# A change to a kernel

A Trainium2 kernel in Tile. Each change is traced through the code before it is run; then its result is given, and at the end why.

## The reference

~~~python
import numpy as np
def setup_inputs():
    m, k, n = 4096, 4096, 4096
    return {
        "a": np.random.randn(m, k).astype(np.float32),
        "b": np.random.randn(k, n).astype(np.float32),
    }
def reference(a: np.ndarray, b: np.ndarray) -> np.ndarray:
    x = np.matmul(a, b)
    return 0.5 * x * (1 + np.tanh(np.sqrt(2 / np.pi) * (x + 0.044715 * x**3)))
import ml_dtypes as _ml_dtypes
import numpy as _np
_setup_inputs, _reference = setup_inputs, reference
def setup_inputs():
    def given(v):
        return v.astype(_np.float32) if getattr(v, "dtype", None) == _np.float64 else v
    return {name: given(v) for name, v in _setup_inputs().items()}
def reference(**inputs):
    out = _reference(**inputs)
    one = not isinstance(out, (tuple, list))
    got = [_np.asarray(v).astype(t) for v, t in zip([out] if one else out, ['float32'])]
    return got[0] if one else tuple(got)
import numpy as _np_drawn
_drawn = setup_inputs
def setup_inputs():
    _np_drawn.random.seed(234168313)
    return _drawn()
~~~

## The kernel

This version passes the check below. Parts that the changes do not touch are left out, as marked.

~~~python
from contextlib import ExitStack
import concourse.bass as bass
import concourse.tile as tile
from concourse import mybir
from concourse._compat import with_exitstack
F32 = mybir.dt.float32
F16 = mybir.dt.float16
BF16 = mybir.dt.bfloat16
U32 = mybir.dt.uint32
I32 = mybir.dt.int32
ACT = mybir.ActivationFunctionType
ALU = mybir.AluOpType
AX = mybir.AxisListType
P = 128
Q = 32
NC = 512
# ... lines 17 to 19 left out
RT = 4
TM = RT * P
# ... lines 22 to 32 left out
QPH = 4
PLAIN = [
# ... lines 35 to 48 left out
QUARTER_B = {"1": "11", "2": "21", "3": "22"}
MADE = ("5", "6", "7", "4")
RAW = {"P1": "11", "P2": "21", "P3": "22"}
NAMES = ("P1", "P2", "P3", "P4", "P5", "P6", "P7")
BUSY = {"PE": 13.0, "DVE": 15.5, "ACT": 18.0, "POOL": 10.4, "SP": 15.5}
UNDER_WAY = {
# ... lines 55 to 66 stand in the diff
    "full": 0.861, "half": 0.876, "wide": 0.983,
    "sum": 1.19, "sum/2": 0.66, "turn": 1.26, "add": 0.68, "add16": 0.69, "small": 0.35, "stat": 2.2,
    "copy": 0.59, "gelu": 0.63, "zero": 0.33, "wide_copy": 2.0, "part": 0.42, "square": 1.06, "weigh": 0.76,
    "POOL": 0.56, "SP": 0.4,
}
EVERY = {
# ... lines 73 to 114 stand in the diff
    def __init__(self):
        self.ops, self.state, self.now = [], {}, BUSY["PE"]
    def add(self, eng, dur, fn, r=(), w=(), size=0, batch=None, after=(), slack=18.0, weight=1.0, every=None):
        o = Op()
        o.every = dur if every is None else every
        o.weight = weight
        o.n, o.eng, o.dur, o.fn, o.size = len(self.ops), eng, dur, fn, size
        deps = set(after)
        r, w = self.halves(r), self.halves(w)
        for tok in r:
            st = self.state.setdefault(tok, [[], [], None, ()])
            deps.update(st[0])
            st[1].append(o)
        for tok in w:
            st = self.state.setdefault(tok, [[], [], None, ()])
# ... lines 130 to 137 left out
        o.deps, o.succ, o.key = deps, [], self.now + (slack if eng != "PE" else 0.0)
        for d in deps:
            d.succ.append(o)
        o.left, o.ready = len(deps), 0.0
# ... lines 142 to 244 left out
def general_path(tc, a, b, out):
    nc = tc.nc
    M, K = a.shape
    _, N = b.shape
# ... lines 249 to 253 left out
        psum_pool = ctx.enter_context(tc.tile_pool(name="gps", bufs=2, space=bass.MemoryType.PSUM))
# ... lines 255 to 287 left out
):
    nc = tc.nc
    M, K = a.shape
    _, N = b.shape
    MH, KH, NH = M // 2, K // 2, N // 2
    NMB = MH // TM
    NNB = NH // NC
    CH = KH // KC
    NX = TM // Q
    W = 2 * NC
    HC = NC // 2
    CELL = 4 * NC
    pool = ctx.enter_context(tc.tile_pool(name="sb", bufs=1))
    psum_pool = ctx.enter_context(tc.tile_pool(name="psum", bufs=1, space=bass.MemoryType.PSUM))
# ... lines 302 to 306 left out
    a_phys = {
        (s, c): pool.tile([P, NJ // 2, TM * 2], F16, name="aT", tag=f"aT{s}{c}")
        for s in range(4) for c in range(CH)
    }
    b_phys = {
        (s, c): pool.tile([P, NJ, NC], F16, name="bR", tag=f"bR{s}{c}")
        for s in range(4) for c in range(CH)
# ... lines 314 to 321 stand in the diff
        elif x < 24:
            t = sums[(x - 16) // 2]
        else:
            t = stages[(x - 24) // 2].rearrange("p x r -> p (x r)")
        return t[:, (x % 2) * CELL : (x % 2 + 1) * CELL]
# ... lines 327 to 348 left out
    def load_a(quad, c, h=None):
        ih, kh = int(quad[0]) - 1, int(quad[1]) - 1
# ... lines 351 to 373 left out
    def turn_a(quad, c, h=None):
# ... lines 375 to 380 left out
        for x, src in parts:
            transpose(a_slot[quad], c, x, src)
    def transpose(slot, c, x, src):
        dst = a_phys[slot, c].bitcast(U32).rearrange("p jj (mb q) -> p jj mb q", q=Q)
        src = src.bitcast(U32).rearrange("p mb (jj q) -> p jj mb q", q=Q)
        nc.vector.transpose(dst[:, :, x, :], src)
    def load_b(quad, c, h=None):
# ... lines 388 to 390 left out
    def raw_b(nb, quad, slot, c, h=None):
        kh, jh = int(quad[0]) - 1, int(quad[1]) - 1
# ... lines 393 to 399 left out
        lists = [fn(*args) for fn, args in pairs]
# ... lines 401 to 410 left out
        nc.scalar.activation(src, src, ACT.Square, accum_out=dst)
    def weigh_first(quad, c, xs):
        ih, kh = int(quad[0]) - 1, int(quad[1]) - 1
# ... lines 414 to 419 left out
        t = pool.tile([P, 2 * NX], F32, name="rows", tag="rows")
# ... lines 421 to 453 left out
    made, post, banks, waiting, later = {}, {}, {}, [], []
    def make_sums(s, q, only=None, h=None):
        got = []
        for which, o, tag in (("a", PRODUCTS[s][2], "aS"), ("b", PRODUCTS[s][3], "bS")):
# ... lines 458 to 463 left out
            if t is None or h:
# ... lines 465 to 472 left out
                    )
                nc.vector.tensor_tensor(out=x, in0=y, in1=z, op=ALU.add if o[2] > 0 else ALU.subtract)
            got.append(t)
            if tag == only:
                made[tag, s, q] = t
# ... lines 478 to 484 stand in the diff
        for j in range(4):
            nc.tensor.matmul(
                acc, sa[:, j // 2, i * P : (i + 1) * P, j % 2], sb[:, j, :],
                start=start and j == 0, stop=stop and j == 3, skip_group_check=True,
            )
    def warm():
        z = cell(sum_cells[0])
# ... lines 492 to 500 left out
        nc.scalar.copy(out=t, in_=src)
        return t
    def plain(n):
        (quad, oa, ob, by_rows), h = PLAIN[n // 2], n % 2
        seen = [x for x in range(len(PLAIN)) if PLAIN[x][0] == quad]
        sa, sb = a_phys[a_slot[oa], 0], b_phys[b_slot[ob], 0]
# ... lines 507 to 534 left out
        sa, sb = made.pop((s, q))
# ... lines 536 to 541 left out
    def flush():
        for i, ih, jh, y in waiting:
# ... lines 544 to 547 left out
        waiting.clear()
# ... lines 549 to 554 left out
    groups = []
    order = list(range(NNB))
    for mb in range(NMB):
        groups += [(mb, nb) for nb in order]
        order = order[-1:] + order[:-1]
    LAST = len(groups) - 1
    def place(gi, i, ih, jh):
        mb, nb = groups[gi]
        r0 = ih * MH + mb * TM + i * P
        c0 = jh * NH + nb * NC
        return r0, c0
    def emit(gi, i, ih, jh, y, src):
        nc.scalar.activation(y, src, ACT.Gelu_apprx_tanh)
        r0, c0 = place(gi, i, ih, jh)
# ... lines 569 to 571 left out
    def settle(name, i):
        X, Y = banks.get(("X", i)), banks.get(("Y", i))
# ... lines 574 to 599 left out
    before = {}
# ... lines 601 to 619 left out
        for what in whats.split():
# ... lines 621 to 672 left out
    plan = Plan()
    zeros = pool.tile([P, 1], F32, name="zero", tag="zero")
    free_cells, free_small = [], [8, 9, 0, 1, 2, 3, 10, 11, 12, 13, 14]
    def pe(s, i, fn, r, cost="full"):
        return plan.add("PE", COST[cost], fn, r=r, w=[("p", s, i)])
    def dve(cost, fn, r, w, **kw):
        return plan.add("DVE", COST[cost], fn, r=r, w=w, every=EVERY.get(cost), **kw)
    def act(cost, fn, r, w, **kw):
        return plan.add("ACT", COST[cost], fn, r=r, w=w, every=EVERY.get(cost), **kw)
    def dma(queue, dst, src, r, w, what, **kw):
        eng = {"POOL": nc.gpsimd, "SP": nc.sync}[queue]
# ... lines 684 to 690 stand in the diff
    def new_cell():
        return free_cells.pop(0)
    def new_unit():
        got = []
        for _ in range(2):
            pairs = [k for k, x in enumerate(free_cells) if x ^ 1 in free_cells[:k]]
            x = free_cells[pairs[0]] & ~1
            free_cells.remove(x)
# ... lines 699 to 704 stand in the diff
        return small[f][:, :]
    UNIT, PIECE = {}, {}
    def unit(nb, name):
        if (nb, name) not in UNIT:
            t = f"u{nb}{name}"
            UNIT[nb, name] = dram_pool.tile([P, QPH, CELL], F16, name="k_unit", tag=t)
        return UNIT[nb, name]
    def piece(nb, name, p):
        if (nb, name, p) not in PIECE:
# ... lines 714 to 716 left out
    def store_unit(nb, name, q, x, after=()):
# ... lines 718 to 724 left out
    def fetch_piece(nb, name, p):
        x = new_cell()
        if p in QUARTER_B:
            k, w = int(QUARTER_B[p][0]) - 1, int(QUARTER_B[p][1]) - 1
            src = unit(nb, name)[:, 2 * k : 2 * k + 2, :].rearrange("p q (j n) -> p (q j) n", n=NC)
# ... lines 730 to 735 left out
    def a_quarter(src, q):
        if src[0] == "raw":
            t = a_phys[src[1], q // 2].rearrange("p x y -> p (x y)")
            return t[:, (q % 2) * CELL : (q % 2 + 1) * CELL], [("a", src[1], q // 2, h) for h in (0, 1)]
        x = src[1][q]
        return cell(x), [c(x)]
# ... lines 742 to 748 left out
    def combine2(dst, wtok, x, y, op, cost="sum"):
        (xa, xt), (ya, yt) = x, y
        def fn():
            nc.vector.tensor_tensor(out=dst, in0=xa, in1=ya, op=ALU.add if op > 0 else ALU.subtract)
        return dve(cost, fn, [*xt, *yt], wtok)
    def copy_quarter(x, src, q):
        ap, toks = a_quarter(src, q)
        act("wide_copy", lambda: nc.scalar.copy(out=cell(x), in_=ap), toks, [c(x)])
    def block(cells, op, x, y, qs=range(QPH)):
        for q in qs:
            combine2(cell(cells[q]), [c(cells[q])], a_quarter(x, q), a_quarter(y, q), op)
    def inner_sum(op, x, y, t=None):
        t = new_cell() if t is None else t
        combine2(cell(t).rearrange("p (jj m) -> p jj m", jj=NJ // 2), [c(t)], x, y, op)
        return t
    def as_inner(x):
        return cell(x).rearrange("p (jj m) -> p jj m", jj=NJ // 2), [c(x)]
    def quarter_pe(s, i, a_op, b_cell, start):
        ap, at = a_op
        def fn():
            products(bank(s, i), ap, cell(b_cell), start, True, i)
# ... lines 770 to 772 left out
    def quarters(s, a_of, b_of, fresh, done=None, used=None, begun=False):
        def quarter(q):
            a_op, x = a_of(q), b_of(q)
            for i in range(RT):
                if not begun or q:
                    quarter_pe(s, i, a_op, x, fresh and q == 0)
                if q == QPH - 1 and done:
                    done(i)
            if used:
                used(q, x)
        return [lambda q=q: quarter(q) for q in range(QPH)]
    def unsplit(*args):
        run(quarters(*args))
    def run(*lists):
        for row in zip(*lists):
            for fn in row:
                fn()
    class Split:
        pass
    def split(s, a_src, b, bits, base=None, lead=None):
        z = Split()
        z.s, z.a, z.bits, z.sum, z.base = s, a_src, bits, {}, base
        z.first = z.last = True
        if lead is not None:
            z.sum, z.base, z.first, lead.last = lead.sum, lead.base, False, False
        z.b, z.prepare = b
# ... lines 799 to 805 stand in the diff
        if p == "6" and z.base:
            ap, at = a_inner(z.a, "21")
        else:
            ap, at = a_inner(z.a, QUARTER_A[p]) if p in QUARTER_A else as_inner(z.sum[p])
        sa = ap.rearrange("p jj (m e) -> p jj m e", e=2)
        rhs, btok, release = z.b(p)
        for r in range(2):
            i = 2 * h + r
            def fn(i=i, r=r):
# ... lines 815 to 821 stand in the diff
            pe(s, i, fn, [*at, *btok], "wide" if p == "1" and z.bits else "half")
        release()
        if p in z.sum and p != "6" and z.last:
            free_cells.append(z.sum.pop(p))
# ... lines 826 to 838 stand in the diff
        if k == 1:
            if z.first and z.base == "made":
                z.sum["5"] = inner_sum(1, x21, x11)
            elif z.first:
                z.sum["5"] = inner_sum(1, x21, x22)
# ... lines 844 to 858 stand in the diff
                    z.sum["3"] = inner_sum(-1, x12, x21, x5)
                else:
                    z.sum["6"] = inner_sum(-1, as_inner(x5), x11, x5)
# ... lines 862 to 869 stand in the diff
            if z.last and not z.base:
                x6 = z.sum.pop("6")
                z.sum["3"] = inner_sum(-1, x12, as_inner(x6), x6)
            j2 = new_small()
# ... lines 874 to 884 stand in the diff
            part_pe(z, "3")
            part_pe(z, "4")
    def stages_of(z, done=None):
        def one(k):
            stage(z, k)
            if k == 4 and done:
                for i in range(RT):
                    done(i)
        return [lambda k=k: one(k) for k in (1, 2, 3, 4)]
    def fetched(nb, name):
        def of(p):
            x = fetch_piece(nb, name, p)
            t = cell(x).rearrange("p (j n) -> p j n", n=HC)
            def rhs(j, wide):
                return cell(x)[:, :NC] if wide else t[:, j, :]
            return rhs, [c(x)], lambda: free_cells.append(x)
# ... lines 901 to 903 left out
    def made_here(unit_cells, release=lambda p: None, ends=lambda: None):
        def quarter(kw):
# ... lines 906 to 918 left out
        def of(p):
            t, toks = quarter(at[p])
            if p == "1":
                toks = toks + quarter("12")[1]
            full = wide_of(unit_cells[2 * (int(at[p][0]) - 1)])
            def rhs(j, wide):
                return full[:, j, :] if wide else t[:, j, :]
            return rhs, toks, (lambda: release(p))
# ... lines 927 to 938 left out
        got = {}
# ... lines 940 to 960 left out
        def of(p):
            if p in got:
                t, toks = t_of(p)
                return (lambda j, wide: t[:, j, :]), toks, (lambda: free_cells.append(got[p]) if p in "74" else None)
            kw = QUARTER_B[p]
            t, toks = quarter(kw)
            if p == "1":
                toks = toks + quarter("12")[1]
            full = wide_of(cells[2 * (int(kw[0]) - 1)])
            def rhs(j, wide):
                return full[:, j, :] if wide else t[:, j, :]
            return rhs, toks, (lambda: free_cells.extend(cells[2:]) if p == "3" else None)
        return of, prepare
    def out_of(gi, i, ih, jh, f):
        t = sm(f)
        act("gelu", lambda: nc.scalar.activation(t, t, ACT.Gelu_apprx_tanh), [("f", f)], [("f", f)])
        store_out(gi, i, ih, jh, f)
    def store_out(gi, i, ih, jh, f):
        r0, c0 = place(gi, i, ih, jh)
        dma("SP", out[r0 : r0 + P, c0 : c0 + NC], sm(f), [("f", f)], [], "out")
        free_small.append(f)
    def out_from(gi, i, ih, jh, s):
        f = new_small()
        act("gelu", lambda: nc.scalar.activation(sm(f), bank(s, i), ACT.Gelu_apprx_tanh),
            [], [("f", f), ("p", s, i)])
        store_out(gi, i, ih, jh, f)
    def copy_out(s, i, f=None):
        f = new_small() if f is None else f
        act("copy", lambda: nc.scalar.copy(out=sm(f), in_=bank(s, i)), [], [("f", f), ("p", s, i)])
        return f
    def add_bank(f, s, i, g=None):
        g = f if g is None else g
        dve("add", lambda: nc.vector.tensor_tensor(out=sm(g), in0=bank(s, i), in1=sm(f), op=ALU.add),
            [("f", f)], [("f", g), ("p", s, i)])
        return g
    def into_bank(f, s, i):
        dve("add", lambda: nc.vector.tensor_tensor(out=bank(s, i), in0=bank(s, i), in1=sm(f), op=ALU.add),
            [("f", f)], [("p", s, i)])
    next_stage = [0]
    rows = [pool.tile([P, 2, NX], F32, name="rows", tag=f"rows{ih}") for ih in range(2)]
    seen_rows = set()
    def turn_quad(mb, quad, slot, pairs):
        ih, kh = int(quad[0]) - 1, int(quad[1]) - 1
        n = NX // 2
        t = rows[ih]
        for h in range(2):
# ... lines 1007 to 1009 left out
            toks = [c(k), c(k + 1)]
            x0 = (ih * MH + mb * TM) // Q + h * n
            batch = (mb, quad, h)
            for g in range(4):
                dma("POOL", s[g * Q : (g + 1) * Q, :, :], a_v[kh, g, :, x0 : x0 + n, :], [], toks,
                    "raw_a", batch=batch)
            for cc in range(CH):
                src = s.rearrange("p x (c r) -> p c x r", c=CH)[:, cc]
                x = slice(h * n, (h + 1) * n)
                dve("turn", lambda cc=cc, x=x, src=src: transpose(slot, cc, x, src), toks, [("a", slot, cc, h)])
            f = new_small()
            for x in range(n):
                r = h * n + x
                act("weigh", lambda x=x, r=r, s=s, f=f: nc.scalar.activation(
                    small[f].bitcast(F16)[:, : 2 * RUN], s[:, x, :], ACT.Square, accum_out=t[:, kh, r : r + 1]),
                    toks, [("rows", ih), ("f", f)], batch=("w", mb, quad, h), slack=60.0)
            free_small.append(f)
        if (mb, ih) in seen_rows:
            dve("small", lambda: nc.vector.tensor_reduce(
                out=stats["a"][:, (2 * mb + ih) * NX : (2 * mb + ih + 1) * NX],
                in_=t.rearrange("p k x -> p x k"), axis=AX.X, op=ALU.add,
            ), [("rows", ih)], [("sa", mb, ih)], slack=60.0)
        seen_rows.add((mb, ih))
    def load_raw(nb, quad, slot):
        got = []
        for cc in range(CH):
            toks = [c(slot * 4 + cc * 2), c(slot * 4 + cc * 2 + 1)]
# ... lines 1037 to 1040 left out
    def square(slot, nb, quad):
        half = quad[1]
        for x in range(8):
            cx = slot * 4 + x // 2
            src = cell(cx)[:, (x % 2) * W : (x % 2 + 1) * W]
            first = (nb, half) not in energy
# ... lines 1047 to 1077 left out
    SB, SA, ST = (16, 17, 18, 19), (20, 21, 22, 23), (24, 25, 26, 27)
    slots = {"a": dict(a_slot), "b": dict(b_slot1)}
    def raw(quad):
        return ("raw", slots["a"][quad])
    def blk(cells):
        return ("blk", cells)
# ... lines 1084 to 1109 left out
        def of(x, jh):
            return cell(x).rearrange("p (j n) -> p j n", n=HC)[:, jh * 4 : (jh + 1) * 4, :], [c(x)]
        got = {}
# ... lines 1113 to 1124 left out
    def fetch_of(nb, name, make):
        if not make:
            return (lambda q: fetch_unit(nb, name, q)), (lambda q, x: free_cells.append(x))
        cells = [fetch_unit(nb, name, q) for q in range(QPH)]
        make_fetched(nb, name, cells)
        return (lambda q: cells[q]), (lambda q, x: free_cells.append(x))
    def c11_direct(gi, X, Y):
        def seed(i):
            act("copy", lambda: nc.scalar.copy(out=bank(Y, i), in_=bank(X, i)), [], [("p", X, i), ("p", Y, i)])
        return seed
    def raw_group(gi, keep_units, makes, fetch=(), next_nb=None, turn=None, pending=None):
        cut = RAW_CUT.get(gi, "").split()
        mb, nb = groups[gi]
        X, Y = 0, 1
# ... lines 1139 to 1168 left out
        first = quarters(X, lambda q: a_quarter(raw("11"), q), lambda q: s11[q], True, c11_direct(gi, X, Y), t1, gi == 1)
# ... lines 1170 to 1237 left out
        def c12(i):
            f = v if v else u
            add_bank(f[i], Y, i)
            out_of(gi, i, 0, 1, f[i])
# ... lines 1242 to 1255 left out
        later_, after = None, lambda: load_next("22", "22")
# ... lines 1257 to 1272 left out
        else:
# ... lines 1274 to 1280 left out
            else:
# ... lines 1282 to 1284 left out
                unsplit(Y, lambda q: a_quarter(blk(s2), q), lambda q: s22[q], False, c12)
            after()
        if next_nb is not None:
            slots["b"] = {"11": sl["11"], "21": sl["12"], "12": sl["21"], "22": sl["22"]}
        if turn:
# ... lines 1290 to 1524 stand in the diff
        k = {id(s): x for x, s in enumerate(stages)}
        for quad in ("12", "21"):
            x = k[id(staged[quad, 1])]
            toks = [c(24 + 2 * x), c(25 + 2 * x)]
            for r in range(NX):
                act("weigh", lambda quad=quad, r=r: weigh_first(quad, 1, (r,)), [], [*toks, ("w0",)],
                    batch=("w0", quad), slack=150.0)
        dve("stat", weigh_first_half, [("w0",)], [("sa", 0, 0), ("sa", 0, 1)], slack=300.0)
    def final_checks():
        s = pool.tile([P, 6], F32, name="seen", tag="seen")
# ... lines 1535 to 1548 left out
    def final_answer():
        row, fs, t, flag = (said[x] for x in ("row", "fs", "t", "flag"))
        dve("stat", lambda: verdict(row, t, flag), [("f", fs[f]) for f in (0, 3)], [("flag",)],
            after=[o for o in plan.ops if o.eng == "PE"][-1:])
        free_small.extend(fs.values())
    def final_read():
        flag = said["flag"]
        def read():
            said["value"] = nc.values_load(
                flag[0:1, 0:1], min_val=0, max_val=1,
                skip_runtime_bounds_check_because="a comparison's result",
            )
        plan.add("ALL", 5.0, read, r=[("flag",)], after=[o for o in plan.ops if o.eng == "PE"][-1:])
    with tc.manual_schedule():
        nc.vector.memset(zeros[:, :], 0.0)
        first_group()
        load_raw(1, "12", slots["b"]["12"])
# ... lines 1566 to 1591 stand in the diff
    stands = half_path(tc, a, b, out)
    with tc.If(stands == 0):
        general_path(tc, a, b, out)
_INS = ['a', 'b']
_OUTS = [((4096, 4096), 'float32')]
def kernel(**inputs):
# ... lines 1598 to 1604 left out
    for name in _INS:
# ... lines 1606 to 1609 left out
        args.append(nc.dram_tensor(f"in_{name}_dram", a.shape, _mybir.dt.from_np(a.dtype), kind="ExternalInput").ap())
    for i, (shape, dtype) in enumerate(_OUTS):
        dt = _mybir.dt.from_np(_np.dtype(dtype))
        args.append(nc.dram_tensor(f"out_{i}_dram", shape, dt, kind="ExternalOutput").ap())
# ... lines 1614 to 1616 left out
    got = tuple(r.results[0][f"out_{i}_dram"] for i in range(len(_OUTS)))
    return got[0]
~~~

## The check

Each version is built for the chip and then run in the instruction-level simulator with its race detector on. The run must end, and the outputs must be finite and agree with the reference within bounds. A version can fail by a data race, a semaphore race, a deadlock, NaN or inf, wrong values, a read of memory that it has not written, or a refusal by the build. The simulator fills memory that was never written with NaN and refuses most reads of bytes that still belong to an earlier tile. Tile gives a tile its slot at its first write; tiles of one tag take their slots in the order in which the code first writes them, while other ready work may be reordered; a deadlock over slots is found when the kernel is built. The race detector takes semaphore waits and drains, with what follows from them, as order. Queue order serves between TensorE's matmuls and transposes, except in the row-tile case below; on another engine it does not order a compute instruction's write after an earlier compute instruction's read, whatever the distance. It also counts as data races, when nothing orders them, two engines on one PSUM bank and 32-partition quadrant, reads included; two matmuls from different row tiles of one tiling mode into one bank and quadrant; and two Pool instructions in which different Q7 cores both read or both write the same 16 partitions, the cores being counted from each operand's start partition. A wait on an engine's compute instruction covers its earlier compute instructions. Most reads of SBUF or PSUM bytes last written under another tensor's name are refused, padding included.

## Change 1, to the kernel above

~~~diff
--- before.py
+++ after.py
@@ -55,12 +55,13 @@
     "POOL": [(0.65, 10.4)] * 5,
     "SP": [(0.62, t) for t in (10.4, 11.2, 12.4, 13.6, 14.6, 15.4, 16.2)],
 }
-LAG = 0.25
-MARGIN = 0.4
+LAG = 0.2
+MARGIN = 0.2
 LANES = 8
 BEGIN = 2.8
+SPREAD = 1.0
 MOVE = {
-    "store": 1.336, "fetch": 1.448, "quarter": 1.683, "piece": 1.326, "out": 0.724, "raw_a": 1.397, "raw_b": 0.685, "tiny": 0.204,
+    "store": 1.31, "fetch": 1.42, "quarter": 1.65, "piece": 1.3, "out": 0.71, "raw_a": 1.37, "raw_b": 0.672, "tiny": 0.2,
 }
 WEIGHT = {"store": 2.33, "fetch": 2.41, "quarter": 2.16, "piece": 2.16, "raw_a": 1.31, "raw_b": 1.18}
 COST = {
@@ -73,42 +74,34 @@
     "sum": 1.14, "sum/2": 0.62, "add": 0.605, "add16": 0.62, "copy": 0.49, "gelu": 0.54, "square": 0.955, "weigh": 0.75,
     "part": 0.34, "turn": 1.2,
 }
-def modes_of(tail=None, early=None, first4=None, **kw):
-    got = {name: mode for mode, names in kw.items() for name in names.split()}
-    return {**got, **{k: v for k, v in (("tail", tail), ("early", early), ("first4", first4)) if v}}
+def modes_of(**kw):
+    return {name: mode for mode, names in kw.items() for name in names.split()}
 def bases_of(all_modes):
     got = {}
-    for gs in (tuple(range(N_RAW, 8)), (8, 9, 10, 11), (12, 13, 14, 15)):
-        early = [g for g in gs if all_modes[g].get("early") == "start"]
-        turn = gs[-1] in TURNS
+    for a, b in ((8, 10), (12, 14)):
         for name in NAMES:
-            if turn and (name in ("P2", "P6") or early and name in ("P1", "P5")):
+            if b == 10 and name in ("P2", "P3", "P6"):
                 continue
-            own = [g for g in gs if not (name == "P3" and (g in TURNS or g in early))]
-            found = []
-            while own and all_modes[own[-1]].get(name, "u") in ("f", "m", "ms"):
-                found.append(own.pop())
-            if len(found) > 1:
-                for g in found:
-                    got[g, name] = "made"
-                got[found[-1], name] = "make"
+            if all(all_modes[g].get(name, "u") in ("f", "m", "ms") for g in (a, a + 1, b, b + 1)):
+                got[a, name], got[b, name] = "make", "made"
     return got
-N_RAW = 7
-RAW_MAKES = {4: ("P1", "P4", "P3"), 5: ("P2",)}
-RAW_CUT = {4: "P7 P3", 5: "P7 P3", 6: "P7 P4", 2: "", 1: "P3"}
+N_RAW = 6
+RAW_MAKES = {5: ("P2",)}
+RAW_CUT = {1: "P3", 2: "", 4: "P7 P3", 5: "P7 P4"}
 GROUPS = {
-    6: modes_of(),
-    7: modes_of(m="P1 P6", ms="P7"),
-    8: modes_of(m="P4 P6 P7", ms="P5", um="P2"),
-    9: modes_of(f="P3", m="P1 P4 P5 P6 P7", ms="P2", tail="v"),
-    10: modes_of(f="P2", m="P1 P3 P5 P7", ms="P6", early="end"),
-    11: modes_of(m="P1 P2 P6 P7", tail="v"),
-    12: modes_of(m="P3 P5 P6 P7"),
-    13: modes_of(f="P2 P5 P7", m="P1 P4", ms="P3 P6"),
-    14: modes_of(f="P1 P2 P3", m="P6 P7", ms="P4 P5"),
-    15: modes_of(f="P2 P6", m="P1 P3 P5", ms="P7", um="P4", tail="v"),
+    6: modes_of(m="P1 P2 P3 P5 P6 P7"),
+    7: modes_of(m="P1 P2 P3 P5 P6 P7"),
+    8: modes_of(m="P1 P2 P3 P5 P6 P7"),
+    9: modes_of(m="P1 P2 P3 P5 P6 P7"),
+    10: modes_of(m="P1 P2 P3 P5 P6 P7"),
+    11: modes_of(m="P1 P2 P3 P5 P6 P7"),
+    12: modes_of(m="P1 P2 P3 P5 P6 P7"),
+    13: modes_of(m="P1 P2 P3 P5 P6 P7"),
+    14: modes_of(m="P1 P2 P3 P5 P6 P7"),
+    15: modes_of(m="P1 P2 P3 P5 P6 P7"),
 }
-TURNS = {7: 2, 11: 3}
+EXTRA = (13, 14, 15)
+TURNS = {6: 2, 10: 3}
 class Op:
     __slots__ = ("n", "eng", "dur", "fn", "deps", "succ", "key", "left", "ready", "start", "end", "size", "weight", "every")
 class Plan:
@@ -314,8 +307,8 @@
     }
     sums = [pool.tile([P, 2 * CELL], F16, name="aD", tag=f"aD{k}") for k in range(4)]
     stages = [pool.tile([P, NX, RUN], F16, name="stage", tag=f"stage{k}") for k in range(2)]
-    small = [pool.tile([P, NC], F32, name="y", tag=f"y{k}") for k in range(15)]
-    PS = [[psum_pool.tile([P, NC], F32, name="acc", tag=f"acc{k}{i}") for i in range(RT)] for k in range(2)]
+    small = [pool.tile([P, NC], F32, name="y", tag=f"y{k}") for k in range(17)]
+    PS = [psum_pool.tile([P, RT, NC], F32, name="acc", tag=f"acc{k}") for k in range(2)]
     def cell(x):
         if x < 16:
             t = b_phys[x // 4, x // 2 % 2].rearrange("p x y -> p (x y)")
@@ -478,7 +471,7 @@
                 return
         made[s, q] = got
     def bank(s, i):
-        return PS[s][i][:, :]
+        return PS[s][:, i, :]
     def products(acc, sa, sb, start, stop, i):
         sa = sa.rearrange("p (jj m e) -> p jj m e", jj=2, e=2)
         sb = sb.rearrange("p (kt n) -> p kt n", n=NC)
@@ -684,7 +677,7 @@
         if what == "unit":
             what = "fetch" if queue == "POOL" else "store"
         weight = WEIGHT.get(what, 1.0)
-        return plan.add(queue, COST[queue], lambda: eng.dma_start(out=dst, in_=src), r=r, w=w, size=MOVE[what],
+        return plan.add(queue, COST[queue], lambda: eng.dma_start(out=dst, in_=src), r=r, w=w, size=MOVE[what] * SPREAD,
                         weight=weight, **kw)
     def c(x):
         return ("c", x)
@@ -699,6 +692,11 @@
             free_cells.remove(x + 1)
             got += [x, x + 1]
         return got
+    def new_chunk():
+        x = min((k for k in free_cells if k ^ 1 in free_cells), key=lambda k: max(map(free_cells.index, (k, k ^ 1)))) & ~1
+        free_cells.remove(x)
+        free_cells.remove(x + 1)
+        return x
     def new_small():
         return free_small.pop(0)
     def sm(f):
@@ -799,7 +797,7 @@
         return z
     def region(s, hw, r):
         h, w = int(hw[0]) - 1, int(hw[1]) - 1
-        return PS[s][2 * h + r][:, w * HC : (w + 1) * HC], ("p", s, 2 * h + r)
+        return PS[s][:, 2 * h + r, w * HC : (w + 1) * HC], ("p", s, 2 * h + r)
     def part_pe(z, p):
         s, hw = z.s, WHERE[p]
         h, w = int(hw[0]) - 1, int(hw[1]) - 1
@@ -815,7 +813,7 @@
                 for j in range(NJ):
                     wide = p == "1" and j == 0 and z.bits
                     nc.tensor.matmul(
-                        PS[s][i][:, :] if wide else PS[s][i][:, w * HC : (w + 1) * HC],
+                        PS[s][:, i, :] if wide else PS[s][:, i, w * HC : (w + 1) * HC],
                         sa[:, j // 2, r * P : (r + 1) * P, j % 2], rhs(j, wide),
                         start=p == "1" and j == 0, stop=j == NJ - 1, skip_group_check=True,
                     )
@@ -826,13 +824,20 @@
     def copy_part(dst, src, cost="part"):
         (d, dt), (x, xt) = dst, src
         act(cost, lambda: nc.scalar.copy(out=d, in_=x), [xt] if xt else [], [dt])
-    def add_part(dst, x, y):
-        (d, dt), (xa, xt), (ya, yt) = dst, x, y
-        dve("part", lambda: nc.vector.tensor_tensor(out=d, in0=xa, in1=ya, op=ALU.add), [xt, yt], [dt])
     def stage(z, k):
         s = z.s
         def of(hw, r):
             return region(s, hw, r)
+        def pair_of(hw):
+            h, w = int(hw[0]) - 1, int(hw[1]) - 1
+            return PS[s][:, 2 * h : 2 * h + 2, w * HC : (w + 1) * HC], [("p", s, 2 * h), ("p", s, 2 * h + 1)]
+        def pair_j(f):
+            return small[f][:, :].rearrange("p (r n) -> p r n", r=2), [("f", f)]
+        def copy_pair(d, x):
+            act("copy", lambda: nc.scalar.copy(out=d[0], in_=x[0]), x[1], d[1])
+        def add_pair(d, x, y):
+            dve("add", lambda: nc.vector.tensor_tensor(out=d[0], in0=x[0], in1=y[0], op=ALU.add),
+                [*x[1], *y[1]], d[1])
         def j(f, r):
             return small[f][:, r * HC : (r + 1) * HC], ("f", f, r)
         x11, x12, x21, x22 = (a_inner(z.a, q) for q in ("11", "12", "21", "22"))
@@ -844,15 +849,13 @@
                 if z.base == "make":
                     combine2(*x21, as_inner(z.sum["5"]), x11, -1)
             part_pe(z, "1")
-            for r in range(2):
-                copy_part(of("11", r), of("21", r))
-            for r in range(2):
-                copy_part(of("12", r), (zeros[:, 0:1].to_broadcast([P, HC]), None), "zero")
+            copy_pair(pair_of("11"), pair_of("21"))
+            copy_pair(pair_of("12"), (zeros[:, 0:1].unsqueeze(2).to_broadcast([P, 2, HC]), []))
             z.prepare(1)
         elif k == 2:
-            part_pe(z, "2")
             x5 = z.sum["5"]
-            part_pe(z, "5")
+            for p in "25" if z.first else "52":
+                part_pe(z, p)
             if z.last:
                 free_cells.remove(x5)
                 if z.base:
@@ -862,8 +865,7 @@
             if z.first:
                 z.sum["7"] = inner_sum(-1, *((x22, x21) if z.base else (x11, x21)))
             z.j5 = new_small()
-            for r in range(2):
-                copy_part(j(z.j5, r), of("12", r))
+            copy_pair(pair_j(z.j5), pair_of("12"))
             z.prepare(2)
         elif k == 3:
             part_pe(z, "6")
@@ -874,11 +876,9 @@
             for r in range(2):
                 copy_part(j(j2, r), of("21", r))
             part_pe(z, "7")
-            for r in range(2):
-                add_part(of("12", r), of("12", r), j(j2, r))
+            add_pair(pair_of("12"), pair_of("12"), pair_j(j2))
             free_small.append(j2)
-            for r in range(2):
-                add_part(of("22", r), of("21", r), j(z.j5, r))
+            add_pair(pair_of("22"), pair_of("21"), pair_j(z.j5))
             free_small.append(z.j5)
             z.prepare(3)
         else:
@@ -1290,235 +1290,154 @@
             old = slots["a"]
             slots["a"] = {"11": old["21"], "12": old["11"], "21": old["12"], "22": old["22"]}
         return later_
-    sets, held_sums = {"X": 0}, []
     BASE = bases_of(GROUPS)
-    def late_group(gi, modes, turn=None, pending=None):
-        mb, nb = groups[gi]
-        new_mb = gi == N_RAW or groups[gi - 1][0] != mb
-        last = gi == LAST
-        X, Y = sets["X"], 1 - sets["X"]
-        cut = {name for name in NAMES if modes.get(name, "u") in ("f", "m", "ms")}
-        p4_first = bool(turn) or "first4" in modes
-        if p4_first:
-            cut.discard("P4")
-        tail_v = "P7" in cut or "P3" in cut and modes.get("tail") == "v" or "P4" in cut
-        tail_v = tail_v or pending is not None and not p4_first
-        if gi == N_RAW:
+    def more_smalls():
+        for x in EXTRA:
+            free_cells.remove(x)
+            for h in range(2):
+                f = len(small)
+                small.append(cell(x)[:, h * W : (h + 1) * W].bitcast(F32))
+                free_small.append(f)
+                for r in range(2):
+                    st = plan.state[("f", f, r)] = [[], [], None, ()]
+                    for y in range(2):
+                        old = plan.state.get(("c", x, y))
+                        if old:
+                            st[0] += old[0]
+                            st[1] += old[1]
+    def late_pair(ga, turn):
+        gs = (ga, ga + 1)
+        mb = groups[ga][0]
+        last = gs[1] == LAST
+        new_mb = ga == N_RAW or groups[ga - 1][0] != mb
+        if ga == N_RAW:
             for q in range(QPH):
                 copy_quarter(ST[q], raw("21"), q)
         elif new_mb:
             block(SA, 1, raw("21"), raw("22"))
-        if new_mb or not held_sums:
+        if new_mb:
             block(SB, -1, blk(SA), raw("11"))
-        s3 = ST
-        if new_mb and gi != N_RAW:
-            block(ST, -1, raw("11"), raw("21"))
-        def early():
-            k = new_unit()
-            turn_quad(groups[gi][0] + 1, "11", slots["a"]["21"], (k[0], k[2]))
-            free_cells.extend(k)
-        held_sums.clear()
-        s4_in_slot = not turn and modes.get("early") != "start"
-        if modes.get("early") == "start":
-            early()
-        if s4_in_slot:
-            if new_mb:
-                s4 = raw("21")
+            if ga != N_RAW:
+                block(ST, -1, raw("11"), raw("21"))
+            if not turn:
                 for q in range(QPH):
-                    dst, toks = a_quarter(s4, q)
+                    dst, toks = a_quarter(raw("21"), q)
                     combine2(dst, toks, a_quarter(raw("12"), q), a_quarter(blk(SB), q), -1)
-            held_sums.append(gi)
-        if turn:
-            k = new_unit()
-            pairs = (k[0], k[2])
-        def fourth():
-            if not s4_in_slot:
-                block(SB, -1, raw("12"), blk(SB))
         source = {
-            "P1": raw("11"), "P2": raw("12"), "P5": blk(SA), "P6": blk(SB), "P7": blk(s3), "P3": raw("21") if s4_in_slot else blk(SB), "P4": raw("22")
+            "P1": raw("11"), "P2": raw("12"), "P5": blk(SA), "P6": blk(SB), "P7": blk(ST), "P4": raw("22"),
+            "P3": blk(SB) if turn else raw("21"),
         }
-        def work(name, s, fresh, done=None, bits=False, lead=None, seen=None):
-            mode = modes.get(name, "u")
-            if mode in ("u", "um"):
-                b_of, used = fetch_of(nb, name, mode == "um")
-                return quarters(s, lambda q: a_quarter(source[name], q), b_of, fresh, done, used)
-            b = {"f": fetched, "m": made_split, "ms": made_stored}[mode](nb, name)
-            z = split(s, source[name], b, bits, BASE.get((gi, name)), lead)
-            if seen is not None:
-                seen.append(z)
-            return stages_of(z, done)
-        p1, u, v, y = {}, {}, {}, {}
-        alone = not {"P1", "P2"} & cut
-        keep_p1 = not alone or "P6" in cut
-        def p1_done(i):
-            if alone:
-                c11_direct(gi, X, Y)(i)
-            if keep_p1:
-                p1[i] = copy_out(X, i)
-        def p2_done(i):
-            if alone:
-                out_from(gi, i, 0, 0, Y)
-                return
-            f = new_small() if "P6" in cut else p1[i]
-            add_bank(p1[i], Y, i, f)
-            out_of(gi, i, 0, 0, f)
-        def p6_done(i):
-            if "P6" not in cut:
-                u[i] = copy_out(X, i)
-            elif tail_v:
-                u[i] = add_bank(p1[i], X, i)
+        def new_a(quad, old):
+            if turn:
+                k = new_chunk()
+                turn_quad(turn, quad, slots["a"][old], (k,))
+                free_cells.extend((k, k + 1))
+        def is_cut(s, name):
+            return GROUPS[gs[s]].get(name, "u") in ("f", "m", "ms")
+        def both(name, fresh, dones, bits):
+            lists, cuts, lead = [], [], None
+            for s in range(2):
+                gi, mode = gs[s], GROUPS[gs[s]].get(name, "u")
+                nb = groups[gi][1]
+                if mode in ("u", "um"):
+                    b_of, used = fetch_of(nb, name, mode == "um")
+                    lists.append(quarters(s, lambda q: a_quarter(source[name], q), b_of, fresh(s), lambda i, s=s: dones(s, i), used))
+                    continue
+                b = {"f": fetched, "m": made_split, "ms": made_stored}[mode](nb, name)
+                shared = is_cut(0, name) and is_cut(1, name)
+                z = split(s, source[name], b, bits(s), BASE.get((ga, name)) if shared else None, lead)
+                lead = z if shared else None
+                lists.append(stages_of(z, lambda i, s=s: dones(s, i)))
+                cuts.append(s)
+            if not cuts:
+                run(lists[0])
+                run(lists[1])
+            elif cuts == [1]:
+                run(lists[1], lists[0])
             else:
-                into_bank(p1[i], X, i)
-                free_small.append(p1[i])
-                u[i] = copy_out(X, i)
-        def p5_done(i):
-            if tail_v and p4_first:
-                dve("add", lambda i=i: nc.vector.tensor_tensor(
-                    out=sm(x4[i]), in0=sm(x4[i]), in1=sm(u[i]), op=ALU.add), [("f", u[i])], [("f", x4[i])])
-                v[i] = add_bank(u[i], Y, i)
-            elif tail_v:
-                v[i] = new_small()
-                add_bank(u[i], Y, i, v[i])
-        def both(xs, ys):
-            if not {xs[0], ys[0]} & cut:
-                run(work(*xs))
-                run(work(*ys))
+                run(lists[0], lists[1])
+        p1, u, v = ({}, {}), ({}, {}), ({}, {})
+        def seed(s, i, f):
+            act("copy", lambda: nc.scalar.copy(out=bank(s, i), in_=sm(f)), [("f", f)], [("p", s, i)])
+        def uncut(name):
+            return lambda s: not is_cut(s, name)
+        def cut(name):
+            return lambda s: is_cut(s, name)
+        def p1_done(s, i):
+            p1[s][i] = copy_out(s, i)
+        def p2_done(s, i):
+            if not is_cut(s, "P2"):
+                out_from(gs[s], i, 0, 0, s)
             else:
-                run(work(*xs), work(*ys))
-        def p2_done_f(i):
-            f = new_small()
-            add_bank(p1[i], Y, i, f)
-            out_of(gi, i, 0, 0, f)
-        def p6_done_f(i):
-            if "P6" in cut:
-                u[i] = add_bank(p1[i], X, i)
+                f = add_bank(p1[s][i], s, i, new_small())
+                out_of(gs[s], i, 0, 0, f)
+            if not is_cut(s, "P6"):
+                seed(s, i, p1[s][i])
+        def p6_done(s, i):
+            if is_cut(s, "P6"):
+                u[s][i] = add_bank(p1[s][i], s, i)
+                if not is_cut(s, "P5"):
+                    seed(s, i, u[s][i])
             else:
-                free_small.append(p1[i])
-                u[i] = copy_out(X, i)
-        def p1_done_f(i):
-            p1[i] = copy_out(X, i)
-        def p5_done_f(i):
-            v[i] = new_small()
-            add_bank(u[i], Y, i, v[i])
-        def c12(i):
-            f = v if tail_v else u
-            add_bank(f[i], Y, i)
-            out_of(gi, i, 0, 1, f[i])
-        def c22_v(i):
-            if last and not p4_first:
-                y[i] = copy_out(X, i)
-                into_bank(u[i], X, i)
-                dve("add", lambda i=i: nc.vector.tensor_tensor(
-                    out=sm(y[i]), in0=sm(y[i]), in1=sm(v[i]), op=ALU.add),
-                    [("f", v[i])], [("f", y[i])])
-                free_small.append(u[i])
+                u[s][i] = copy_out(s, i, p1[s][i])
+        def p5_done(s, i):
+            v[s][i] = new_small()
+            if is_cut(s, "P5"):
+                add_bank(u[s][i], s, i, v[s][i])
             else:
-                y[i] = new_small()
-                add_bank(v[i], X, i, y[i])
-                if "P4" in cut:
-                    add_bank(u[i], X, i)
-            out_of(gi, i, 1, 1, y[i])
-        def c22(i):
-            y[i] = copy_out(X, i)
-            add_bank(y[i], Y, i)
-            out_of(gi, i, 1, 1, y[i])
-        def c21(i):
-            if tail_v and not last:
-                add_bank(u[i], X, i)
-                out_of(gi, i, 1, 0, u[i])
-            elif not last or i < RT - 1:
-                out_from(gi, i, 1, 0, X)
+                copy_out(s, i, v[s][i])
+        def p7_done(s, i):
+            y = add_bank(v[s][i], s, i, new_small())
+            if is_cut(s, "P4"):
+                add_bank(u[s][i], s, i)
+            out_of(gs[s], i, 1, 1, y)
+        def p4_done(s, i):
+            add_bank(u[s][i], s, i)
+            out_of(gs[s], i, 1, 0, u[s][i])
+            if not is_cut(s, "P3"):
+                seed(s, i, v[s][i])
+                free_small.append(v[s][i])
+        def p3_done(s, i):
+            if not is_cut(s, "P3"):
+                if last and s == 1 and i == RT - 1:
+                    out_halves(gs[s], i, 0, 1, s)
+                else:
+                    out_from(gs[s], i, 0, 1, s)
             else:
-                r0, c0 = place(gi, i, 1, 0)
-                for k, (queue, eng) in enumerate((("SP", nc.sync), ("ACT", nc.scalar))):
-                    f = new_small()
-                    act("copy", lambda k=k, f=f: nc.scalar.activation(
-                        small[f][:, :HC], PS[X][i][:, k * HC : (k + 1) * HC], ACT.Gelu_apprx_tanh),
-                        [], [("f", f), ("p", X, i)])
-                    plan.add(queue, 0.1, lambda k=k, f=f, eng=eng: eng.dma_start(
-                        out=out[r0 : r0 + P, c0 + k * HC : c0 + (k + 1) * HC], in_=small[f][:, :HC]),
-                        r=[("f", f)], size=0.35)
-        if pending and not p4_first:
-            run(pending(), work("P1", X, True, p1_done_f, "P6" not in cut))
-            if last:
-                final_answer()
-            both(("P2", Y, True, p2_done_f), ("P6", X, False, p6_done_f))
-            if last:
-                final_read()
-            fourth()
-            both(("P5", Y, True, p5_done_f), ("P7", X, True, lambda i: c22_v(i), "P4" not in cut))
-            both(("P3", Y, True, lambda i: c12(i), not last), ("P4", X, "P4" in cut, lambda i: c21(i), not last))
-            if modes.get("early") == "end":
-                early()
-            sets["X"] = Y
-            return None
-        x4 = {}
-        if p4_first:
-            def p4_done(i, s=X):
-                x4[i] = copy_out(s, i)
-            if pending:
-                leads = []
-                before_ = pending(leads)
-                run(before_, work("P4", X, True, p4_done, True, leads[0]))
-            else:
-                run(work("P4", X, True, p4_done))
-            X, Y = Y, X
-        if turn:
-            turn_quad(turn, "22", slots["a"]["22"], pairs)
-            if "early" not in GROUPS.get(gi - 1, ()):
-                turn_quad(turn, "11", slots["a"]["21"], pairs)
-        both(("P1", X, True, p1_done, "P6" not in cut), ("P2", Y, not alone, p2_done))
+                add_bank(v[s][i], s, i)
+                out_of(gs[s], i, 0, 1, v[s][i])
+        new_a("11", "21")
+        both("P1", lambda s: True, p1_done, uncut("P2"))
+        new_a("12", "11")
         if last:
             final_answer()
-        if turn:
-            turn_quad(turn, "12", slots["a"]["11"], pairs)
-        both(("P6", X, False, p6_done, not tail_v), ("P5", Y, True, p5_done, not tail_v))
+        both("P2", cut("P2"), p2_done, uncut("P6"))
+        both("P6", cut("P6"), p6_done, uncut("P5"))
         if last:
             final_read()
-        fourth()
         if turn:
-            turn_quad(turn, "21", slots["a"]["12"], pairs)
-        def c21_turn(i):
-            f = x4[i]
-            add_bank(f, X, i)
-            out_of(gi, i, 1, 0, f)
-        if tail_v:
-            both(("P7", X, True, c22_v, True), ("P3", Y, True, c12))
-            if modes.get("early") == "end":
-                early()
-            if p4_first:
-                for i in range(RT):
-                    c21_turn(i)
-            elif "P4" in cut:
-                sets["X"] = Y
-                return lambda seen=None: work("P4", X, True, c21, True, None, seen)
-            else:
-                run(work("P4", X, False, c21))
-            sets["X"] = Y
-        else:
-            run(work("P7", X, False, c22))
-            if p4_first:
-                for i in range(RT):
-                    c21_turn(i)
-                run(work("P3", Y, False, c12))
-            elif "P3" in cut:
-                for i in range(RT):
-                    add_bank(u[i], Y, i)
-                run(work("P4", X, False, c21), work("P3", Y, True, c12))
-                if modes.get("early") == "end":
-                    early()
-            else:
-                run(work("P4", X, False, c21))
-                run(work("P3", Y, False, c12))
-                if modes.get("early") == "end":
-                    early()
-            sets["X"] = X
+            block(SB, -1, raw("12"), blk(SB))
+        new_a("21", "12")
+        both("P5", cut("P5"), p5_done, lambda s: False)
+        both("P7", lambda s: True, p7_done, uncut("P4"))
+        both("P4", cut("P4"), p4_done, uncut("P3"))
+        new_a("22", "22")
+        both("P3", cut("P3"), p3_done, lambda s: False)
         if turn:
-            free_cells.extend(k)
             old = slots["a"]
             slots["a"] = {"11": old["21"], "12": old["11"], "21": old["12"], "22": old["22"]}
+    def out_halves(gi, i, ih, jh, s):
+        r0, c0 = place(gi, i, ih, jh)
+        for k, (queue, eng) in enumerate((("SP", nc.sync), ("ACT", nc.scalar))):
+            f = new_small()
+            act("copy", lambda k=k, f=f: nc.scalar.activation(
+                small[f][:, :HC], PS[s][:, i, k * HC : (k + 1) * HC], ACT.Gelu_apprx_tanh),
+                [], [("f", f), ("p", s, i)])
+            plan.add(queue, 0.1, lambda k=k, f=f, eng=eng: eng.dma_start(
+                out=out[r0 : r0 + P, c0 + k * HC : c0 + (k + 1) * HC], in_=small[f][:, :HC]),
+                r=[("f", f)], size=0.35 * SPREAD)
     REFETCH = (4,)
-    SQUARES = {(g, q) for g in ((1, 2, 5) if N_RAW == 6 else (2, 5, 6)) for q in ("11", "12", "21", "22", "end")}
+    SQUARES = {(g, q) for g in (1, 2, 5) for q in ("11", "12", "21", "22", "end")}
     SQUARES |= {(3, "12")} | {(4, q) for q in ("11", "21", "22", "end")}
     said = {}
     def first_weights():
@@ -1566,26 +1485,22 @@
         load_raw(1, "22", slots["b"]["22"])
         first_weights()
         free_cells.extend(ST)
-        pending = raw_group(1, NAMES if N_RAW == 6 else (), RAW_MAKES.get(1, ()), next_nb=2)
+        pending = raw_group(1, NAMES, RAW_MAKES.get(1, ()), next_nb=2)
         pending = raw_group(2, NAMES, RAW_MAKES.get(2, ()), next_nb=3, pending=pending)
         raw_group(3, ("P1", "P2", "P5"), (), turn=1, pending=pending)
         free_cells.extend(ST)
         pending = raw_group(4, ("P3", "P4", "P6", "P7"), RAW_MAKES.get(4, ()), fetch=("P5", "P7"), next_nb=0)
-        pending = raw_group(5, NAMES, RAW_MAKES.get(5, ()), next_nb=1 if N_RAW == 7 else None, pending=pending)
-        if N_RAW == 7:
-            raw_group(6, NAMES, RAW_MAKES.get(6, ()), pending=pending)
+        raw_group(5, NAMES, RAW_MAKES.get(5, ()), pending=pending)
         for x in ST:
             free_cells.remove(x)
         free_small.extend((4, 5, 6, 7))
         for slot in ("11", "12", "21", "22"):
             free_cells.extend(slot_cells(slots["b"][slot]))
-        pending = None
-        for gi, modes in GROUPS.items():
-            if gi < N_RAW:
-                continue
-            if gi == LAST:
+        more_smalls()
+        for gi in range(N_RAW, LAST, 2):
+            if gi + 1 == LAST:
                 final_checks()
-            pending = late_group(gi, modes, TURNS.get(gi), pending)
+            late_pair(gi, TURNS.get(gi))
         plan.emit()
     return said["value"]
 def kernel_body(tc: tile.TileContext, a: bass.AP, b: bass.AP, out: bass.AP):
~~~

### Trace

1. The hunks, in order.
   - LAG, MARGIN, MOVE and SPREAD: planner timings only.
   - `modes_of`, `bases_of`, `N_RAW = 6`, RAW_CUT and GROUPS: which products are cut, and in which groups. EXTRA names the cells that `more_smalls` takes, TURNS the groups with a turn.
   - `small` grows from 15 to 17 tiles of `[P, NC]` F32. PSUM goes from eight one-bank tiles to two `[P, RT, NC]` tiles.
   - `bank`, `region` and `part_pe` are re-indexed into the new PSUM tiles.
   - The DMA size is multiplied by SPREAD, and `new_chunk` is added.
   - `stage` uses pair copies and adds, and the order "52" for a follower.
   - `late_group` is replaced by `more_smalls`, `late_pair` and `out_halves`. The main sequence loses raw group 6.

2. PSUM space. One tile is 4 × 512 × 4 = 8192 bytes per partition, so two are 16 KiB, which is all eight banks. Eight 2 KiB tiles gave the same total. `PS[s][:, i, :]` starts at i × 2048 bytes, so each matmul stays in one bank. This closes.

3. Pair operands. `pair_of("12")` is `PS[s][:, 0:2, 256:512]`, two banks read or written by one ScalarE or VectorE instruction in fp32. `add_pair` has one PSUM input and one SBUF input in both uses, as the Trainium skill's PSUM page requires (at most one tensor input from PSUM for VectorE). `copy_pair` is ScalarE, PSUM to PSUM or to SBUF, or from the zero source to PSUM. The zero source is `[P,1]` unsqueezed to `[P,1,1]` and broadcast to `[P,2,HC]`. The tokens name both banks. No fault here.

4. SBUF space, since `small` grows by 4 KiB. The shapes come first.
   - K = 4096 gives KH = 2048. A `b_phys` tile holds cells x//4, x//2%2, so two cells of CELL = 2048 F16 elements, or 8192 bytes. With `[P, NJ, NC]` that gives NJ = 8 and CH = 2.
   - `aT`: `[P, 4, 1024]` F16 is 8192 bytes; 4 slots × 2 = 8 tiles, 65536 bytes.
   - `bR`: 8 tiles × 8192 = 65536 bytes.
   - `aD`: 4 tiles of 2 × 2048 F16, 32768 bytes.
   - `stage`: each holds two cells through `cell(x)` for x from 24 to 27, so 2 × 8192 = 16384 bytes.
   - The sum so far is 180224 bytes.

5. Is the stage size right? RUN is in a line left out. The DVE transpose views `src` as U32 "p mb (jj q)" with q = 32 and jj = NJ // 2 = 4, so 128 words or 256 F16 elements. That makes RUN = 256, and `[P, 16, 256]` F16 is 8192 bytes. This confirms step 4.

6. Adding `small`: before, 15 × 2048 = 30720, in all 210944. After, 17 × 2048 = 34816, in all 215040. The Trainium skill's SBUF page gives 224 KiB active per partition and 16 KiB of DMA-descriptor scratch: 229376 − 16384 = 212992. The earlier version leaves 2048 bytes for `zero` (one word), `rows0` and `rows1` (128 bytes each), `rows`, `seen` and the statistics. The new total passes the limit by 2048 bytes before any of those are counted.

7. Could the extra tiles cost nothing? All 17 have tags of their own, `y0` to `y16`, in a `bufs=1` pool. The printed list `free_small = [8, 9, 0, 1, 2, 3, 10, 11, 12, 13, 14]`, later extended by 4 to 7, never names 15 or 16, and `more_smalls` starts its new indices at `len(small)` = 17. So no printed line writes y15 or y16. A tile gets its slot at its first write, so an allocator that reserves only for written tiles would not see them. If the pool's size is taken over its tags, they count. The printed lines do not decide this. A scratch size set in the omitted lines of `kernel` could also move the limit.

8. `more_smalls`: are cells 13, 14 and 15 free? The four b slots return cells 0 to 15 just before, so `free_cells.remove(x)` finds them. Each gives two F32 views of W × 2 = 2048 bytes under the same tile's name, and the cell's earlier readers and writers are copied into the new tokens. Closed by `st[0] += old[0]` and `st[1] += old[1]`.

9. Count of small buffers in `late_pair`: 15 + 6 = 21. P1 takes 8; P6 keeps those 8 as `u`; P5 adds 8 for `v`, making 16; P7 adds two `j5` and a passing `j2` or `y`. That is about 19, so no pop from an empty list is seen.

10. Cells: 28 less 12 for SA, SB and ST less 3 leaves cells 0 to 12. Two cut streams with four cells each and shared sums of two or three fit. For a follower with order "52", part 5 appends x5 and part 2 runs before `free_cells.remove(x5)`. In mode `m` the printed `of` of `made_here` returns the existing `quarter(at[p])`, so x5 stays listed.

11. Turn at group 6: `new_a("11", "21")` overwrites slot 21 first, but ST was filled by `copy_quarter(ST[q], raw("21"), q)` and P3 uses `blk(SB)`. Slot 11 is overwritten after P1. Slot 12 is overwritten after `block(SB, -1, raw("12"), blk(SB))`. Slot 22 follows P4. The final map matches.

12. Bases: groups 8 and 10 share all but P2, P3 and P6, whose sources the turn at 10 changes or needs raw. Groups 12 and 14 share all. In group 8 the SB and ST blocks precede the in-place `combine2(*x21, …)`. No stale operand.

13. Accumulation: P4 is the only uncut product. P7 is run with bits = `uncut("P4")`, so its first matmul writes the full bank and P4 adds to P7. Then `add_bank(u…)` gives the lower-left block. P3 follows with a fresh start after `p4_done` has read the bank, and the token `("p", s, i)` orders the two.

14. Raw groups: the list now ends at 5 with cut "P7 P4", the value that 6 had as the last one. All of nb 1, 2, 3 and 0 have their units kept by groups 1 to 5, and SQUARES takes its (1, 2, 5) form.

15. Weighing: the dataflow traced holds up. The one fault found is space: 215040 bytes of large tiles against 212992, met when the pool is laid out and so ahead of any run. The doubt is whether never-written tags count. The forecast is a refusal by the build for lack of SBUF space.

Verdict before the run: the build refuses it (chance of passing: 27 in 100).

### Result

The version was refused by the build.

~~~text
ValueError: Not enough space for pool "sb" with 211.5625 kb per partition, max_allocated=0 in MemoryType.SB. There was 207.8740234375 kb per partition left
  Pool allocated at kernel.py:293
  line 1530, in kernel: kernel_body(tc, *args)
  line 1507, in kernel_body: stands = half_path(tc, a, b, out)
~~~

## Trying a fix

Steps 6 and 7 found this fault: the message asks 211.5625 kb for pool "sb" and leaves 207.8740234375, so tags y15 and y16 do count. Dropping these two 2 kb tiles, which no printed line names, gives 207.5625 kb; `more_smalls` then numbers its views from 15.

~~~diff
--- before.py
+++ after.py
@@ -308,5 +308,5 @@
     sums = [pool.tile([P, 2 * CELL], F16, name="aD", tag=f"aD{k}") for k in range(4)]
     stages = [pool.tile([P, NX, RUN], F16, name="stage", tag=f"stage{k}") for k in range(2)]
-    small = [pool.tile([P, NC], F32, name="y", tag=f"y{k}") for k in range(17)]
+    small = [pool.tile([P, NC], F32, name="y", tag=f"y{k}") for k in range(15)]
     PS = [psum_pool.tile([P, RT, NC], F32, name="acc", tag=f"acc{k}") for k in range(2)]
     def cell(x):
~~~

The pool falls to 207.5625 kb, 0.31 kb under the space left. The free list named only buffers 0 to 14, so no printed writer loses a buffer; with six views from cells 13, 14 and 15 the late pairs still have 21, against about 19 needed. What remains is a fault that the refusal hid: the one-element `pairs` handed to `turn_quad`, whose use stands in left-out lines. A pass is more likely than not. Chance of passing: 77 in 100.

The patched version passed the check.

The run confirms that two `small` tiles fewer let the pool fit, and that the rest of the change builds and passes the check with 21 buffers; neither it nor the refusal gives the number needed at once. The patched version was not run on a chip. The patch cures the fault and gives up only two buffers that no printed line hands out. The printed lines show no second place to mend.

## Why change 1 failed

The rule is one slot per tag at its full size: in a `bufs=1` pool each `tag=f"y{k}"` adds its bytes, whether or not a printed line uses the tile. The rule rests on the tags in the code, the limit on the message. Before the change `range(15)` kept the pool within that limit. `more_smalls` is no second burden, since its views lie in existing cells.

On a chip. The build refuses this version, so no program exists and nothing reaches a chip.

The trace in hindsight. The forecast was right, by the right cause; steps 4 and 5 and the tile totals of step 6 decided it.

Step 6 is false in its limit: "229376 − 16384 = 212992" should be 212863, so "leaves 2048 bytes" is 1919, and "passes the limit by 2048 bytes" is 2177. Step 15 repeats the limit of 212992.

Step 12 is false in "share all but P2, P3 and P6" and "Groups 12 and 14 share all". P4 is in no `GROUPS` mode, so it is "u" and has no base: groups 8 and 10 share P1, P5 and P7, and 12 and 14 share all but P4.

The result settles step 7's doubt: tags without a printed write count. Steps 8 to 14 were first run in the patched version, whose pass shows no fault in their lines; it does not prove each count.

To carry over. When a change adds tiles with tags of their own to a nearly full pool with `bufs=1`, add up every tag in bytes against the space left, including tags that no printed line uses.
